# A change to a kernel

A Trainium2 kernel in Tile. Each change is traced through the code before it is run; then its result is given, and at the end why.

## The inputs

From the reference program:

~~~python
D_MODEL = 1024
BATCH = 1
SEQ = 512
DEPTH = 2
CHUNK = 64
N_MIXERS = 2
N_MAMBA = (DEPTH + 1) // 2
N_RWKV = DEPTH // 2
N_VRES = max(N_RWKV - 1, 0)
D_FF = 2816
FFN_HALF = 0.5
NORM_EPS = 1e-6
N_NORMS = 6
M_EXPAND = 2
M_D_INNER = M_EXPAND * D_MODEL
M_HEADDIM = 64
M_HEADS = M_D_INNER // M_HEADDIM
M_GROUPS = 8
M_HPG = M_HEADS // M_GROUPS
M_D_STATE = 128
M_D_CONV = 4
M_CONV_DIM = M_D_INNER + 2 * M_GROUPS * M_D_STATE
M_D_IN_PROJ = M_D_INNER + M_CONV_DIM + M_HEADS
M_DT_MIN = 0.001
M_DT_MAX = 0.1
M_NORM_EPS = 1e-5
R_HEAD = 64
R_HEADS = D_MODEL // R_HEAD
R_DECAY_LORA = 64
R_AAA_LORA = 64
R_MV_LORA = 32
R_GATE_LORA = 128
R_N_SHIFT = 6
R_LNX_EPS = 64e-5
R_L2_EPS = 1e-12
kernel_name = "hybrid_mamba2_rwkv7_macaron_sandwich"
_first_inputs = setup_inputs
_narrow_inputs = setup_inputs
~~~

The reference program's inputs, by name, type and shape:

~~~text
x: float32 [1, 512, 1024]
norms: float32 [2, 6, 1024]
ffn_w_in: float32 [2, 2, 1024, 5632]
ffn_w_out: float32 [2, 2, 2816, 1024]
m_in_proj: float32 [1, 1024, 6176]
m_conv_w: float32 [1, 4, 4096]
m_conv_b: float32 [1, 4096]
m_dt_bias: float32 [1, 32]
m_A_log: float32 [1, 32]
m_D: float32 [1, 32]
m_norm_w: float32 [1, 2048]
m_out_proj: float32 [1, 2048, 1024]
r_mix: float32 [1, 6, 1024]
r_w_rkv: float32 [1, 3, 1024, 1024]
r_w_o: float32 [1, 1024, 1024]
r_w0: float32 [1, 1024]
r_w1: float32 [1, 1024, 64]
r_w2: float32 [1, 64, 1024]
r_a0: float32 [1, 1024]
r_a1: float32 [1, 1024, 64]
r_a2: float32 [1, 64, 1024]
r_v0: float32 [0, 1024]
r_v1: float32 [0, 1024, 32]
r_v2: float32 [0, 32, 1024]
r_g1: float32 [1, 1024, 128]
r_g2: float32 [1, 128, 1024]
r_k_k: float32 [1, 1024]
r_k_a: float32 [1, 1024]
r_r_k: float32 [1, 16, 64]
r_lnx_w: float32 [1, 1024]
r_lnx_b: float32 [1, 1024]
~~~

## The kernel

This version passes the check below. Parts that the changes do not touch are left out, as marked.

~~~python
from contextlib import ExitStack
from itertools import chain
import numpy as np
import concourse.bass as bass
import concourse.bacc as bacc
import concourse.tile as tile
from concourse import mybir
from concourse.bass_utils import run_bass_kernel_spmd
F32 = mybir.dt.float32
F32R = mybir.dt.float32r
I32 = mybir.dt.int32
AF = mybir.ActivationFunctionType
ALU = mybir.AluOpType
ORDERED = {mybir.EngineType.Activation, mybir.EngineType.DVE, mybir.EngineType.Pool}
PSUM = bass.MemoryType.PSUM
DRAM = bass.MemoryType.DRAM
P = 128
T = 512
HT = 256
HALF = (slice(0, 256), slice(256, 512))
SLAB = 1024
D = 1024
KD = D // P
DFF = 2816
KF = DFF // P
EPS = 1e-6
MG = 8
MH = 32
MEPS = 1e-5
V_NORM = 0
V_CW = 96
V_CB = V_CW + 128
V_D = V_CB + 32
V_NW = V_D + 16
V_DT = V_NW + 16
V_AL = V_DT + 1
V_MIX = V_AL + 32
V_W0 = V_MIX + 48
V_A0 = V_W0 + 8
V_KK = V_A0 + 8
V_KA = V_KK + 8
V_RK = V_KA + 8
V_LW = V_RK + 8
V_LB = V_LW + 8
V_END = V_LB + 8
C_ID, C_ONE, C_TRI = 0, 128, 256
C_END = 384
R_SCAN, R_AB, R_G, R_BO, R_CM, R_SEL = 0, 512, 640, 1024, 1152, 1280
R_END = 1536
NP = 8
DECAY = float(np.exp(-0.5))
REPS = 64e-5
def step(g, n=1):
    for _ in range(n):
        next(g, None)
class Stream:
    def __init__(self, nc, raw, split, aps, ahead=6, split_ahead=4):
        self.nc, self.raw, self.split, self.aps = nc, raw, split, aps
        self.loaded, self.parts = [], []
        self.pos = 0
        self.lo_eng = nc.vector
        self.ahead, self.split_ahead = ahead, split_ahead
        self.limit = len(aps)
        self.hold = False
    def _load(self, upto):
        while len(self.loaded) < min(upto + 1, self.limit):
            ap = self.aps[len(self.loaded)]
            n = ap.shape[-1]
            t = self.raw.tile([P, SLAB], F32, tag="raw", name=f"raw{len(self.loaded)}")
            self.nc.sync.dma_start(t[:, :n], ap)
            self.loaded.append((t, n))
    def _split(self, upto):
        while len(self.parts) < min(upto + 1, self.limit):
            i = len(self.parts)
            self._load(i)
            t, n = self.loaded[i]
            hi = self.split.tile([P, SLAB], F32R, tag="whi", name=f"whi{i}")
            lo = self.split.tile([P, SLAB], F32R, tag="wlo", name=f"wlo{i}")
            self.nc.scalar.copy(hi[:, :n], t[:, :n])
            self.lo_eng.tensor_tensor(out=lo[:, :n], in0=t[:, :n], in1=hi[:, :n].bitcast(F32), op=ALU.subtract)
            self.parts.append((hi, lo))
    def pause_after(self, n):
        self.limit = self.pos + n
    def resume(self):
        self.limit = len(self.aps)
        self._load(self.pos + 3)
    def prefetch(self, i=None):
        i = self.pos - 1 if i is None else i
        self._load(i if self.hold else i + self.ahead)
        self._split(i if self.hold else i + self.split_ahead)
    def load_ahead(self, n):
        self._load(self.pos - 1 + n)
    def get(self):
        i = self.pos
        self.pos += 1
        self.prefetch(i)
        return self.parts[i]
class Stage:
    TAIL = 4
    def __init__(self, t, gi, scale):
        self.t, self.nc, self.gi, self.scale = t, t.nc, gi, scale
    def slabs(self):
        raise NotImplementedError
    def pre_x(self, hf, k):
        t, sl = self.t, HALF[hf]
        if hf == 0:
            if k == 0:
                self.x, self.sqs = [], []
                self.rs = t.slot("rs")
            self.x.append((t.slot("xh", F32R), t.slot("xl", F32R)))
        g = t.vec[:, self.gi * 8 + k: self.gi * 8 + k + 1]
        xh, xl = self.x[k]
        self.nc.scalar.mul(xh[:, sl], t.h[k][:, sl], g)
        t.stt(xl[:, sl], t.h[k][:, sl], g, xh[:, sl].bitcast(F32), ALU.mult, ALU.subtract)
    def ready(self, hf):
        self.sqs.append(self.t.squares(hf, 4))
    def early(self, hf):
        return iter(())
    def rms_rows(self, hf):
        t = self.t
        t.row_sums(self.sqs[hf], 2)
        r = t.row_rstd(2, 1.0 / D, EPS)
        yield
        self.nc.scalar.copy(self.rs[:, HALF[hf]], t.row_spread(r, 2))
        yield
    def head(self, hf):
        raise NotImplementedError
    def start(self):
        for hf in range(2):
            for k in range(KD):
                self.pre_x(hf, k)
            self.ready(hf)
            for _ in self.head(hf):
                pass
    def update(self, hf, k, z):
        h = self.t.h[k][:, HALF[hf]]
        self.t.tt(h, h, z, ALU.add, self.nc.gpsimd if k % 2 else self.nc.vector)
        self.pre_x(hf, k)
    def body(self, nxt):
        raise NotImplementedError
class Trunk:
    def __init__(self, ctx, tc, ins, out, plan=("ffn0", "mamba", "ffn1", "ffn2", "rwkv", "ffn3")):
        nc = self.nc = tc.nc
        self.tc, self.ins = tc, ins
        self.const = ctx.enter_context(tc.tile_pool(name="const", bufs=1))
        self.small = ctx.enter_context(tc.tile_pool(name="small", bufs=4))
        self.ps = ctx.enter_context(tc.tile_pool(name="ps", bufs=8, space=PSUM))
        self.dram = ctx.enter_context(tc.tile_pool(name="dram", bufs=1, space=DRAM))
        raw = ctx.enter_context(tc.tile_pool(name="raw", bufs=4))
        split = ctx.enter_context(tc.tile_pool(name="split", bufs=8))
        self.slots = ctx.enter_context(tc.tile_pool(name="slots", bufs=56))
# ... lines 152 to 154 left out
        self.stream = Stream(nc, raw, split, [ap for s in stages for ap in s.slabs()])
        self.h = [self.slot("h") for _ in range(KD)]
        x = ins["x"].rearrange("p (k t) -> p k t", k=KD)
        self.vec = self.const.tile([P, V_END], F32, tag="vec", name="vec")
        self.cst = self.const.tile([P, C_END], F32, tag="cst", name="cst")
        nc.scalar.dma_start(self.vec[:, :V_CW], ins["vec"][:, :V_CW])
        for hf in range(2):
# ... lines 162 to 165 left out
        nc.sync.dma_start(self.cst, ins["cst"])
        nc.sync.dma_start(self.vec[:, V_CW:], ins["vec"][:, V_CW:])
        self.ident = self.cst[:, C_ID:C_ID + P]
        self.ones = self.cst[:, C_ONE:C_ONE + P]
# ... lines 170 to 173 left out
        first.start()
        for i, st in enumerate(stages):
            st.body(stages[i + 1] if i + 1 < len(stages) else Output(self, out))
    def slot(self, name, dtype=F32):
        return self.slots.tile([P, T], dtype, tag="s", name=name)
    def bank(self, name):
        return self.ps.tile([P, T], F32, tag="ps", name=name)
    def mm(self, out, lhsT, rhs, start, stop=True):
        self.nc.tensor.matmul(out, lhsT, rhs, start=start, stop=stop, skip_group_check=True)
    def mm3(self, out, w, x, start, stop):
        self.mm(out, w[0], x[0], start, False)
        self.mm(out, w[0], x[1], False, False)
        self.mm(out, w[1], x[0], False, stop)
    def parts(self, t):
        hh, hl = self.slot("hh", F32R), self.slot("hl", F32R)
        self.nc.scalar.copy(hh, t)
        self.nc.vector.tensor_tensor(out=hl, in0=t, in1=hh.bitcast(F32), op=ALU.subtract)
        return hh, hl
    def tt(self, out, a, b, op, eng=None):
        (eng or self.nc.vector).tensor_tensor(out=out, in0=a, in1=b, op=op)
    def stt(self, out, a, s, b, op0, op1):
        self.nc.vector.scalar_tensor_tensor(out=out, in0=a, scalar=s, in1=b, op0=op0, op1=op1)
    def rsqrt(self, y, x):
        nc = self.nc
        p, n = x.shape
        t = self.small.tile([P, 64], F32, tag="rs_t", name="rs_t")[:p, :n]
        g = self.small.tile([P, 64], F32, tag="rs_g", name="rs_g")[:p, :n]
# ... lines 201 to 209 left out
    def new_rs(self):
        self.rs_bank = self.bank("rs_bank")
    def row_sums(self, ssq, nb, acc=None):
        acc = self.rs_bank if acc is None else acc
        for b in range(nb):
            for j, s in enumerate(ssq):
                self.mm(acc[:, b:b + 1], s[:, b * P:(b + 1) * P], self.ones[:, 0:1],
                        start=(b == 0 and j == 0), stop=(j == len(ssq) - 1))
    def row_rstd(self, nb, mean, eps, acc=None):
        acc = self.rs_bank if acc is None else acc
        ms = self.small.tile([P, 32], F32, tag="ms", name="ms")[:, :nb]
        self.nc.vector.tensor_scalar(out=ms, in0=acc[:, :nb], scalar1=mean, scalar2=eps, op0=ALU.mult, op1=ALU.add)
        r = self.small.tile([P, 32], F32, tag="rr", name="rr")[:, :nb]
        self.rsqrt(r, ms)
        return r
    def row_spread(self, r, nb, rb=None):
        rb = self.rs_bank[:, HT:] if rb is None else rb
        for b in range(nb):
            self.mm(rb[:, b * P:(b + 1) * P], r[:, b:b + 1].broadcast_to([P, P]), self.ident, start=(b == 0))
        return rb
    def squares(self, hf, step, eng=None):
        res = []
        for k in range(KD):
            s2, h = self.slot("sq")[:, :HT], self.h[k][:, HALF[hf]]
            if k % 2 and not eng:
                self.tt(s2, h, h, ALU.mult)
            else:
                self.nc.scalar.square(s2, h)
            if k % step:
                self.tt(res[-1], res[-1], s2, ALU.add, eng or (self.nc.vector if hf else self.nc.gpsimd))
            else:
                res.append(s2)
        return res
    def out_phase(self, get, nk, gi, scale, nxt, side=None, wide=False):
        nc = self.nc
        mps = range(2) if wide else range(4)
        acc = [[self.bank(f"acc{hf}{mp}") for mp in mps] for hf in range(1 if side and not wide else 2)]
        side = side or iter(())
        def mm(hf, m, k, w, x):
            o = acc[hf][m // 2][:, (m % 2) * HT:(m % 2 + 1) * HT]
            c = (k % 2 * 4 + m % 4 if wide else m) * P
            self.mm3(o, [a[:, c:c + P] for a in w], [a[:, HALF[hf]] for a in x], k == 0 and m % 2 == 0, k == nk - 1)
        slab = lambda k: self.stream.get() if k % 2 == 0 or not wide else ws[-1]
        ws, xs, last = [], [], []
        tail = nk if len(acc) == 1 else 0 if wide else nxt.TAIL
        deep = tail == 8 < nk
        order = ExitStack()
        if wide:
            order.enter_context(self.tc.manual_schedule(engines=ORDERED))
        for k in range(nk):
            if deep and k == nk - tail:
                self.stream.pause_after(tail)
            if not deep or k < nk - tail:
                ws.append(slab(k))
            xs.append(get(k))
            if k < nk - tail:
                for m in range(2 * len(mps)):
                    for hf in range(2):
                        mm(hf, m, k, ws[-1], xs[-1])
                step(side)
            elif len(acc) == 1:
                for m in range(KD):
                    mm(0, m, k, ws[-1], xs[-1])
                    step(side)
        for _ in side:
            pass
        order.close()
        def products(hf, mp):
            for m in (2 * mp, 2 * mp + 1):
                for k in range(nk - tail, nk):
                    mm(hf, m, k, ws[k], xs[k])
        def across(hf, mps, ks=range(0 if wide else nk - tail, nk)):
            for k in ks:
                if k == len(ws):
                    ws.append(slab(k))
                for mp in mps:
                    for m in (2 * mp, 2 * mp + 1):
                        mm(hf, m, k, ws[k], xs[k])
        tg, sqs = [[], []], [[], []]
        def evac(hf, mp):
            a, sq = acc[hf][mp], self.slot("sq")
            nc.scalar.square(sq, a)
            if mp in (1, 2):
                self.tt(sqs[hf][0], sqs[hf][0], sq, ALU.add, nc.gpsimd)
            else:
                sqs[hf].append(sq)
            z = self.slot("tg")
            for j in range(2):
# ... lines 298 to 301 left out
        def norm(hf):
            self.row_sums([s[:, v] for s in sqs[hf] for v in HALF], 2)
            r = self.row_rstd(2, 1.0 / D / scale ** 2, EPS / scale ** 2)
            yield
# ... lines 306 to 310 left out
            for k in range(KD):
                nxt.update(hf, k, tg[hf][k // 2][:, HALF[k % 2]])
                if k % 2:
                    yield
            yield from nxt.early(hf)
        with self.tc.manual_schedule(engines=ORDERED):
# ... lines 317 to 335 left out
            else:
                if len(acc) == 1:
                    acc.append([self.bank(f"acc1{mp}") for mp in range(4)])
                for mp in range(4):
# ... lines 340 to 373 left out
            else:
# ... lines 375 to 386 left out
                for _ in nxt.head(1):
                    pass
            self.stream.hold = False
            self.stream.prefetch()
    def proj(self, outs, x, t0, n, m=P, step=P, first=True, side=None):
        for k in range(KD):
            for o, w, c in outs:
                self.mm3(o, [a[:, c + k * step: c + k * step + m] for a in w], [a[:, t0:t0 + n] for a in x[k]],
                         first and k == 0, k == KD - 1)
            if side and k in (3, 7):
                next(side, None)
class Output(Stage):
    def __init__(self, t, out):
        self.t, self.nc = t, t.nc
        self.o = out.rearrange("p (k t) -> p k t", k=KD)
    def update(self, hf, k, z):
        self.t.tt(z, z, self.t.h[k][:, HALF[hf]], ALU.add, self.nc.gpsimd if k % 2 else self.nc.vector)
        (self.nc.sync if k % 2 else self.nc.scalar).dma_start(self.o[:, k, HALF[hf]], z)
    def ready(self, hf):
        pass
    def head(self, hf):
        return iter(())
    def rms_rows(self, hf):
        return iter(())
class Ffn(Stage):
    HEAD = 2
    def slabs(self):
        f = {0: 0, 4: 1, 6: 2, 10: 3}[self.gi]
        return [self.t.ins["win"][f, j] for j in range(2 * KF)] + [self.t.ins["wout"][f, j] for j in range(KF)]
    def head(self, hf):
        t = self.t
        if hf == 0:
            self.hw = [t.stream.get() for _ in range(2 * self.HEAD)]
            self.hb, self.hid = [], {}
        banks = [t.bank("head") for _ in range(self.HEAD)]
        self.hb.append(banks)
        for k in range(KD):
            for j in range(self.HEAD):
                for i in range(2):
                    ms = slice(k * P, (k + 1) * P)
                    t.mm3(banks[j][:, HALF[i]], [a[:, ms] for a in self.hw[2 * j + i]],
                          [a[:, HALF[hf]] for a in self.x[k]], k == 0 and i == 0, k == KD - 1)
            yield
    def start(self):
        t = self.t
        t.stream.hold = True
        self.hb, self.hid, self.hw = [[t.bank("head") for _ in range(self.HEAD)] for _ in HALF], {}, []
        def tile(hf, m):
            for k in range(KD):
                t.mm3(self.hb[hf][m // 2][:, HALF[m % 2]], [a[:, k * P:(k + 1) * P] for a in self.hw[m]],
                      [a[:, HALF[hf]] for a in self.x[k]], k == 0 and m % 2 == 0, k == KD - 1)
        for hf in range(2):
            for k in range(KD):
                self.pre_x(hf, k)
                if hf == 0 and k in (1, 7):
                    self.hw.append(t.stream.get())
            for m in range(2):
                tile(hf, m)
        for m in range(2, 2 * self.HEAD):
            self.hw.append(t.stream.get())
            for hf in range(2):
                tile(hf, m)
        self.ready(0)
        self.ready(1)
        t.stream.hold = False
        t.stream.prefetch()
    def gate(self, j, sl, n, gu):
        t = self.t
        g, u = t.slot("g")[:, :n], t.slot("u")[:, :n]
        if j not in self.hid:
            self.hid[j] = t.slot("hid")
        t.tt(g, gu[0], self.rs[:, sl], ALU.mult)
        self.nc.scalar.activation(g, g, AF.Silu)
        t.tt(u, gu[1], self.rs[:, sl], ALU.mult)
        t.tt(self.hid[j][:, sl], g, u, ALU.mult)
    def body(self, nxt):
        t = self.t
        def gates(hf):
            for j in range(self.HEAD):
                b = self.hb[hf][j]
                self.gate(j, HALF[hf], HT, [b[:, HALF[0]], b[:, HALF[1]]])
        for _ in self.rms_rows(0):
            pass
        gates(0)
        rows = self.rms_rows(1)
        for j in range(self.HEAD, KF):
            gu = []
            for i in range(2):
                gu.append(t.bank("gu"))
                t.proj([(gu[i], t.stream.get(), 0)], self.x, 0, T)
                if j == self.HEAD:
                    step(rows)
# ... lines 479 to 484 left out
class Mamba(Stage):
    def slabs(self):
        ins = self.t.ins
        return [ins["mdt"]] + [ins["min"][j] for j in range(48)] + [ins["mout"][j] for j in range(16)]
    def head(self, hf):
        t = self.t
        if hf == 0:
            self.hw = [t.stream.get() for _ in range(4)]
            self.dtb, self.xb, self.hb = t.bank("dt"), t.bank("x0"), []
        b = t.bank("head")
        self.hb.append(b)
        for k in range(KD):
            x = [a[:, HALF[hf]] for a in self.x[k]]
            t.mm3(self.dtb[:MH, HALF[hf]], [a[:, k * MH:(k + 1) * MH] for a in self.hw[0]], x,
                  k == 0 and hf == 0, k == KD - 1)
            for i in range(2):
                t.mm3(b[:, HALF[i]], [a[:, k * P:(k + 1) * P] for a in self.hw[1 + i]], x,
                      k == 0 and i == 0, k == KD - 1)
            t.mm3(self.xb[:, HALF[hf]], [a[:, k * P:(k + 1) * P] for a in self.hw[3]], x,
                  k == 0 and hf == 0, k == KD - 1)
            yield
    def softplus(self, out, x, n):
        t, nc = self.t, self.nc
        sm = lambda nm: t.small.tile([P, P], F32, tag="sp_" + nm, name=nm, bufs=1)[:, :n]
# ... lines 509 to 521 left out
    def body(self, nxt):
        t, nc = self.t, self.nc
        vec, rs = t.vec, self.rs
        sm = lambda nm: t.small.tile([P, P], F32, tag="m_" + nm, name=nm, bufs=1)
        rows_d = t.dram.tile([2, MH, T], F32, tag="mrows", name="mrows")
        yn_d = t.dram.tile([2 * MG, P, T], F32, tag="myn", name="myn")
# ... lines 528 to 530 left out
        def conv(raws):
            a = [t.slot("conv") for _ in raws]
            w = lambda ti, j: vec[:, V_CW + ti * 4 + j: V_CW + ti * 4 + j + 1]
            for z, (raw, ti) in zip(a, raws):
                nc.scalar.activation(z, raw, AF.Identity, scale=w(ti, 3), bias=vec[:, V_CB + ti: V_CB + ti + 1])
            yield
            for z, (raw, ti) in zip(a, raws):
                for s in (1, 2, 3):
                    t.stt(z[:, s:], raw[:, :T - s], w(ti, 3 - s), z[:, s:], ALU.mult, ALU.add)
# ... lines 540 to 543 left out
        def scaled(bank):
            r = t.slot("raw")
            t.tt(r, bank, rs, ALU.mult)
            return r
        def start():
            yield
            for hf in range(2):
                t.row_sums(self.sqs[hf], 2, t.rs_bank[:, 2 * hf:])
            r = t.row_rstd(4, 1.0 / D, EPS)
            yield
# ... lines 554 to 559 left out
            for i in range(2):
                for hf in range(2):
                    t.tt(raw0[i][:, HALF[hf]], self.hb[hf][:, HALF[i]], rs[:, HALF[hf]], ALU.mult)
            bc = conv([(raw0[0], 16), (raw0[1], 24)])
            next(bc)
# ... lines 565 to 576 left out
            t.mm(pa[:, :P], t.tri, da, True)
            t.mm(pa[:, P:2 * P], t.ones, da, False)
            for c in range(4):
                t.mm(pr[:MH, c * P:(c + 1) * P], da[:, c * MH:(c + 1) * MH], t.tri, c == 0)
            ar, er = t.slot("ar"), t.slot("er")
            nc.vector.tensor_copy(ar[:MH], pr[:MH])
            nc.sync.dma_start(rows_d[0], ar[:MH])
            nc.scalar.activation(er[:MH], pr[:MH], AF.Exp)
            nc.sync.dma_start(rows_d[1], er[:MH])
            nc.vector.tensor_copy(acum, pa[:, :P])
            t.tt(ee, pa[:, P:2 * P], acum, ALU.subtract)
# ... lines 588 to 600 left out
        def load(g):
            rows[g], erows[g] = [], []
            for h in range(4 * g, 4 * g + 4):
                for i, lst in ((0, rows), (1, erows)):
                    lst[g].append(t.slot("row"))
                    nc.sync.dma_start(lst[g][-1], rows_d[i, h:h + 1, :].broadcast_to([P, T]))
        def ssd(g, Bf, Cf, x0, x1, z0, z1):
            heads = range(4 * g, 4 * g + 4)
            hs = slice(4 * g, 4 * g + 4)
            rw, er = rows.pop(g), erows.pop(g)
            v4 = lambda z: z.rearrange("p (c i) -> p c i", c=4)
            pb, pcb = t.bank("BT"), t.bank("CB")
# ... lines 613 to 622 left out
            for cp in range(2):
                px = t.bank("xT")
                for c in range(2):
                    for q, xf in enumerate((x0, x1)):
                        nc.tensor.transpose(px[:, (2 * c + q) * P:(2 * c + q + 1) * P],
                                            xf[:, (2 * cp + c) * P:(2 * cp + c + 1) * P], t.ident)
# ... lines 629 to 634 left out
                xe.append(b)
            for hl, h in enumerate(heads):
                r = rw[hl]
                for c in range(4):
                    nc.vector.tensor_scalar(out=r[:, c * P:(c + 1) * P], in0=r[:, c * P:(c + 1) * P],
                                            scalar1=acum3[:, c, h:h + 1], scalar2=0.0, op0=ALU.subtract, op1=ALU.min)
                nc.scalar.activation(r, r, AF.Exp)
            for r, e in zip(rw, er):
                t.tt(e, e, Cf, ALU.mult, nc.gpsimd)
                t.tt(r, r, cb, ALU.mult)
# ... lines 645 to 657 left out
            yield
            ys, sqs = [], []
            for q, (xf, zf) in enumerate(((x0, z0), (x1, z1))):
                py = t.bank("y")
                for c in range(4):
                    for part in range(2):
                        if part and not c:
                            continue
                        for hh in range(2):
# ... lines 667 to 671 left out
                            else:
                                t.mm(o, st[c - 1][:, hl * 64:hl * 64 + 64], er[hl][:, c * P:(c + 1) * P], False)
                y = t.slot("y")
                t.stt(y, xf, vec[:, V_D + 2 * g + q: V_D + 2 * g + q + 1], py, ALU.mult, ALU.add)
                t.tt(y, y, zf, ALU.mult, nc.gpsimd)
                s2 = t.slot("sq")
                nc.scalar.square(s2, y)
                ys.append(y)
                sqs.append(s2)
            if g + 1 < MG:
                load(g + 1)
            t.tt(sqs[0], sqs[0], sqs[1], ALU.add, nc.gpsimd)
            yield
            ga = t.bank("g_acc")
            t.row_sums([sqs[0]], 4, ga)
            r = t.row_rstd(4, 1.0 / 256, MEPS, ga)
            yield
            rb = t.row_spread(r, 4, t.bank("g_rb"))
            for q in range(2):
                nw = vec[:, V_NW + 2 * g + q: V_NW + 2 * g + q + 1]
                t.stt(ys[q], ys[q], nw, rb, ALU.mult, ALU.mult)
                nc.sync.dma_start(yn_d[2 * g + q], ys[q])
            yield
        def project(side=None):
            o = t.bank("pj")
            t.proj([(o, t.stream.get(), 0)], self.x, 0, T, side=side)
            return o
        yl, yp = [], []
        def ahead(loads, parts):
            for k in range(len(yl), min(loads, 2 * MG)):
                yl.append(t.slot("yn"))
                nc.sync.dma_start(yl[k], yn_d[k])
            for k in range(len(yp), min(parts, 2 * MG)):
                yp.append(t.parts(yl[k]))
                yl[k] = None
        order = ExitStack()
        order.enter_context(t.tc.manual_schedule(engines=ORDERED))
        t.stream.lo_eng = nc.gpsimd
        first = start()
        next(first)
        last = project(first)
        o = project(first)
        for _ in range(2):
            first.send(last)
            last, o = o, project()
        back = ssd(0, *first.send(last))
        step(back)
        feats = {1: []}
        for n in range(7, 6 * MG + 1):
# ... lines 721 to 726 left out
            if s == 5:
                for i in (4, 5):
                    nc.scalar.activation(feats[g][i], feats[g][i], AF.Silu)
                for _ in back:
                    pass
                back = ssd(g, *feats.pop(g))
                feats[g + 1] = []
            if g > 1 or s == 5:
                step(back)
            if n >= 6 * MG - 2:
                ahead(n - 6 * MG + 4, n - 6 * MG + 3)
            if n < 6 * MG:
                o = project()
            if g == 1 and s < 5:
                step(back)
            if s in (1, 3):
                *_, (feats[g][s - 1], feats[g][s]) = conv([(feats[g][i], 16 + 8 * i + g if i < 2 else 2 * g + i - 2)
                                                         for i in (s - 1, s)])
        def get(k):
            ahead(k + 5, k + 3)
            return yp[k]
        def rest():
            for s in (1, 2, 3, 2):
                next(back)
                for _ in range(s):
                    yield
            yield from back
        t.out_phase(get, 2 * MG, self.gi + 1, self.scale, nxt, side=rest(), wide=True)
class Rwkv(Stage):
    HEAD = 4
    MORE = 2
    TAIL = 8
    def slabs(self):
        ins = self.t.ins
        k, r, v = ([ins["rkrv"][8 * m + j] for j in range(8)] for m in range(3))
        (w1, a1, g1), (w2a2, g2) = ([ins[n][j] for j in range(c)] for n, c in (("rl1", 3), ("rl2", 2)))
        return k + [w1, a1, w2a2] + r + v + [g1] + [g2] + [ins["rwo"][j] for j in range(8)]
    def pre_x(self, hf, k):
        pass
    def rms_rows(self, hf):
        return iter(())
    def ready(self, hf):
        pass
    def early(self, hf):
        t = self.t
        sq = t.squares(hf, 4, self.nc.vector)
        if hf == 0:
            self.om = t.small.tile([P, 48], F32, tag="om", name="om", bufs=1)
            self.nc.vector.tensor_scalar(out=self.om, in0=t.vec[:, V_MIX:V_MIX + 48], scalar1=-1.0, scalar2=1.0,
                                         op0=ALU.mult, op1=ALU.add)
        yield
        t.row_sums(sq, 2)
        self.r = t.row_rstd(2, 1.0 / D, EPS)
        yield
    def mix(self, i, sl, xs, head=False):
        t, nc, prev = self.t, self.nc, None
        a, b = max(sl.start, 1), sl.stop
        def split(k, m, x):
            nc.scalar.copy(x[0][:, sl], m[:, sl])
            t.tt(x[1][:, sl], m[:, sl], x[0][:, sl].bitcast(F32), ALU.subtract,
                 nc.gpsimd if head or k % 3 != 2 else nc.vector)
        for k in range(KD):
            c, u, m = i * 8 + k, self.u[k], t.slot("xm")
            if len(xs) <= k:
                xs.append((t.slot("xmh", F32R), t.slot("xml", F32R)))
            if k % 2 or head:
                nc.scalar.mul(m[:, sl], u[:, sl], self.om[:, c:c + 1])
            else:
                nc.vector.tensor_scalar(out=m[:, sl], in0=u[:, sl], scalar1=self.om[:, c:c + 1], scalar2=None, op0=ALU.mult)
            t.stt(m[:, a:b], u[:, a - 1:b - 1], t.vec[:, V_MIX + c:V_MIX + c + 1], m[:, a:b], ALU.mult, ALU.add)
            if prev:
                split(*prev)
            prev = k, m, xs[k]
            yield
        split(*prev)
    def head(self, hf):
        t = self.t
        sl = HALF[hf]
        if hf == 0:
            self.hw = []
            self.u = [t.slot("u") for _ in range(KD)]
            self.xk, self.pk = [], []
        rb = t.row_spread(self.r, 2, t.bank("rows")[:, :HT])
        mx = self.mix(2, sl, self.xk, True)
        for k in range(KD):
            t.stt(self.u[k][:, sl], t.h[k][:, sl], t.vec[:, self.gi * 8 + k: self.gi * 8 + k + 1], rb, ALU.mult, ALU.mult)
            next(mx)
            if hf == 0 and k == 1:
                for i in range(self.HEAD):
                    t.stream.lo_eng = self.nc.gpsimd if i == 2 else self.nc.vector
                    self.hw.append(t.stream.get())
            yield
            if k:
                self.keys(hf, k - 1)
                yield
        next(mx, None)
        self.keys(hf, KD - 1)
        yield
        if hf == 0:
            for i in range(self.MORE):
                t.stream.lo_eng = self.nc.gpsimd
                self.hw.append(t.stream.get())
                t.stream.lo_eng = self.nc.vector
                for k in range(KD):
                    self.keys(hf, k, self.HEAD + i)
                yield
    def keys(self, hf, k, i=None):
        t, sl = self.t, HALF[hf]
        for j in range(len(self.hw)) if i is None else (i,):
            if len(self.pk) <= j:
                self.pk.append(t.bank("pk"))
            t.mm3(self.pk[j][:, sl], [a[:, k * P:(k + 1) * P] for a in self.hw[j]], [a[:, sl] for a in self.xk[k]],
                  hf == 0 and k == 0, k == KD - 1)
    def body(self, nxt):
        t, nc = self.t, self.nc
        vec = t.vec
        ps = lambda i, v: vec[:, v + i: v + i + 1]
        ls = lambda z, c: z[:, c * 64:(c + 1) * 64]
        h_d = t.dram.tile([KD, P, T], F32, tag="rh", name="rh")
        k_d = t.dram.tile([NP, P, T], F32, tag="rk", name="rk")
        gd = t.dram.tile([P, 4, NP, P], F32, tag="rgd", name="rgd")
        td = t.dram.tile([P, 2, 32, 32], F32, tag="rtd", name="rtd")
        rd = t.dram.tile([P, 32, 32], F32, tag="rrd", name="rrd")
        ard = t.dram.tile([4, 2, P, 4, 256], F32, tag="rard", name="rard")
        bkd = t.dram.tile([4, 2, P, 4, 256], F32, tag="rbkd", name="rbkd")
        rc = []
        for j in range(3):
            z = t.slot("rc")
            nc.sync.dma_start(z, t.ins["rcst"][:, j * T:(j + 1) * T])
            rc.append(z)
        for k in range(KD):
            nc.sync.dma_start(h_d[k], t.h[k])
        scan_mask = rc[0]
        m_ab, m_g = rc[1][:, 0:P], rc[1][:, P:P + 256]
        bones, cmat, sel = rc[2][:, 0:P], rc[2][:, P:2 * P], rc[2][:, 2 * P:2 * P + 2]
        sm = lambda nm, n: t.small.tile([P, n], F32, tag=nm, name=nm, bufs=1)
        hka, ka1, hwa = sm("hka", 8), sm("ka1", 8), sm("hwa", 16)
        nc.vector.tensor_scalar(out=hka, in0=vec[:, V_KA:V_KA + 8], scalar1=0.5, scalar2=None, op0=ALU.mult)
        nc.vector.tensor_scalar(out=ka1, in0=hka, scalar1=-1.0, scalar2=1.0, op0=ALU.mult, op1=ALU.add)
        nc.vector.tensor_scalar(out=hwa, in0=vec[:, V_W0:V_W0 + 16], scalar1=0.5, scalar2=None, op0=ALU.mult)
        epc = t.small.tile([P, NP, 8], F32, tag="epc", name="epc", bufs=1)
        kss = sm("kss", 64)
        t.stream.split_ahead = 3
        t.stream.pause_after(29 - len(self.pk))
        def col_sums(acc, j, sq, nb, first):
            for b in range(nb):
                c = 2 * (nb * j + b)
                t.mm(acc[:, c:c + 2], sq[:, b * P:(b + 1) * P], sel, first and b == 0)
        def head_rows(out, r, j, nb):
            for b in range(nb):
                for h in range(2):
                    c = 2 * (nb * j + b) + h
                    t.mm(out[h * 64:h * 64 + 64, b * P:(b + 1) * P], r[:, c:c + 1].broadcast_to([P, 64]),
                         t.ident, b == 0)
            return out
        def key_out(i, bank):
            k, sq = t.slot("k"), t.slot("sq")
            nc.scalar.copy(k, bank)
            nc.scalar.activation(sq, bank, AF.Square, scale=ps(i, V_KK))
            nc.sync.dma_start(k_d[i], k)
            return sq
        def project(x):
            o = t.bank("pj")
            t.proj([(o, t.stream.get(), 0)], x, 0, T)
            return o
        def low(out, x, first, last):
            w = t.stream.get()
            for k in range(KD):
                t.mm3(out, [a[:, k * P:(k + 1) * P] for a in w], x[k], first and k == 0, last and k == KD - 1)
        xw, xa, x, xv, xg = [], [], [], [], []
        allt = slice(0, T)
        mx = chain(self.mix(1, allt, xw), self.mix(4, allt, xa), self.mix(0, allt, x))
        sqs = {i: key_out(i, self.pk[i]) for i in range(len(self.pk))}
        kacc = t.bank("kacc")
        pw = t.bank("lora")
        for i in range(len(self.pk), KD):
            o = project(self.xk)
            for j in list(sqs):
                col_sums(kacc, j, sqs.pop(j), 4, j == 0)
            step(mx, 5)
            sqs[i] = key_out(i, o)
        low(pw, xw, True, False)
        col_sums(kacc, 7, sqs.pop(7), 4, False)
        step(mx, 7)
        low(pw, xa, False, True)
        step(mx, 3)
        hid = t.slot("lh")
        nc.scalar.activation(hid[0:64], pw[0:64], AF.Tanh)
        nc.scalar.copy(hid[64:P], pw[64:P])
        wah = t.parts(hid)
        nc.vector.tensor_scalar(out=kss, in0=kacc[:, :64], scalar1=1e-24, scalar2=None, op0=ALU.max)
        kr_n = sm("krn", 64)
        t.rsqrt(kr_n, kss)
        step(mx, 10)
        w2a2 = t.stream.get()
        abd = []
        for tag in ("whi", "wlo"):
            z = t.stream.split.tile([P, SLAB], F32, tag=tag, name="abd")
            nc.gpsimd.memset(z, 0.0)
            abd.append(z)
        def lora2(rows, i):
            o = t.bank("lora2")
            t.mm3(o, [a[rows, i * P:(i + 1) * P] for a in w2a2], [a[rows, :] for a in wah], True, True)
            return o
        c8 = lambda z: z.rearrange("p (c t) -> p c t", c=8)
        qs = lambda z: z.rearrange("p (q s t) -> p q s t", q=4, s=2)
        near = lambda z: z.rearrange("p (q s t) -> p q s t", q=4, s=4)[:, :, 1:3, :]
        far = lambda z: z.rearrange("p (q s t) -> p q s t", q=4, s=4)[:, :, ::3, :]
        st, ks = {}, {}
        def load_k(i):
            ks[i] = t.slot("k")
            nc.sync.dma_start(ks[i], k_d[i])
        def rates(i):
            lw, la = lora2(slice(0, 64), i), lora2(slice(64, P), i)
            st[i] = [t.slot("sg"), t.slot("al"), t.slot("ep"), head_rows(t.bank("hrow"), kr_n, i, 4)]
            sg, al = st[i][:2]
            nc.scalar.activation(sg, lw, AF.Tanh, scale=0.5, bias=hwa[:, i:i + 1])
            nc.scalar.activation(al, la, AF.Tanh, scale=0.5, bias=hwa[:, 8 + i:9 + i])
        def decay(i):
            sg, al, e, _ = st[i]
            nc.vector.tensor_scalar(out=sg, in0=sg, scalar1=1.0, scalar2=None, op0=ALU.add)
            nc.vector.tensor_tensor_scan(out=sg, data0=scan_mask, data1=sg, initial=0.0, op0=ALU.mult, op1=ALU.add)
            nc.scalar.activation(e, sg, AF.Exp, scale=-0.5 * DECAY)
            nc.scalar.activation(sg, sg, AF.Exp, scale=0.5 * DECAY)
        def operands(i):
            en, al, e, rows = st.pop(i)
            k = ks.pop(i)
            ar = t.stream.split.tile([P, SLAB], F32, tag="whi", name="ars")
            bk = t.stream.split.tile([P, SLAB], F32, tag="wlo", name="bks")
# ... lines 956 to 973 left out
        def finish_ops(i, pr):
            ar, bk, e = st[i]
            t.tt(far(ar), qs(pr), qs(e), ALU.mult)
            for d, z in ((ard, ar), (bkd, bk)):
                nc.sync.dma_start(d[:, i // 4, :, i % 4, :].transpose([1, 0, 2]), z.rearrange("p (q x) -> p q x", q=4))
        def gram(i):
            bk, bd = st.pop(i)[1], abd[i % 2]
            pm = t.bank("gram")
            for c in range(8):
                c2, cq = c % 2, c // 2
                t.mm(pm[c2 * 64:c2 * 64 + 64, cq * P:(cq + 1) * P], near(bk)[:, cq, c2, :], bd[:, c * P:(c + 1) * P], cq == 0)
            return pm
        def keep(i, pm):
            gs = t.slot("gs")
            c4 = lambda z: z.rearrange("p (c t) -> p c t", c=4)
            t.tt(c4(gs), c4(pm), m_ab.unsqueeze(1).broadcast_to([P, 4, P]), ALU.mult)
            nc.sync.dma_start(gd[:, :, i, :], c4(gs))
        def invert():
            am = [t.slot("am") for _ in range(4)]
            gsrc = gd.rearrange("(c b s) q i (h t) -> c b (q i h) s t", c=2, b=2, h=2)
            for c2 in range(2):
                for bb in range(2):
                    for j in range(2):
                        dst = am[2 * bb + j][c2 * 64:c2 * 64 + 64, :].rearrange("p (s t) -> p s t", s=16)
                        nc.sync.dma_start(dst, gsrc[c2, bb][:, j * 16:(j + 1) * 16, bb * 32:bb * 32 + 32])
            yield
            tm = [t.stream.raw.tile([P, 32, 32], F32, tag="raw", name="tm") for _ in range(2)]
# ... lines 1001 to 1015 left out
            for b in range(2):
                nc.sync.dma_start(td[:, b], tm[b])
            rt = [t.slot("rt") for _ in range(2)]
            for j in range(2):
                nc.scalar.copy(rt[j].rearrange("p (t s) -> p t s", t=16), tm[0][:, :, j * 16:(j + 1) * 16].transpose([0, 2, 1]))
                nc.sync.dma_start(rd[:, j * 16:(j + 1) * 16, :], rt[j].rearrange("p (t s) -> p t s", t=16))
        ident = t.ident
        arb, tz, sb = [], [], []
        def buffers(gq):
            z2 = [t.stream.split.tile([P, SLAB], F32, tag=tag, name="arb") if gq else
                  t.stream.raw.tile([P, SLAB], F32, tag="raw", name="arb") for tag in ("whi", "wlo")]
            arb.append([z2[j // 2][:, (j % 2) * T:(j % 2 + 1) * T] for j in range(4)])
            tz.append([t.slot("tz") for _ in range(2)])
            sb.append(t.slot("S"))
            for z in z2 + tz[-1] + sb[-1:]:
                nc.gpsimd.memset(z, 0.0)
# ... lines 1032 to 1035 left out
        def load(cq, gq):
            un = units[cq, gq] = {"ar": [], "bk": []}
            for j in range(2):
                for nm, src in (("ar", ard), ("bk", bkd)):
                    z = t.slot(nm)
                    nc.sync.dma_start(z.rearrange("p (i x) -> p i x", i=2), src[cq, gq, :, 2 * j:2 * j + 2, :])
                    un[nm].append(z)
            for il in range(4):
                for h in range(2):
                    hp = slice(64 * h, 64 * h + 64)
                    nc.sync.dma_start(arb[gq][il][hp].rearrange("p (c h t) -> p c h t", c=2, h=2)[:, :, h, :],
                                      ard[cq, gq, hp, il, :].rearrange("p (c t) -> p c t", c=2))
        def inverses(cq, gq):
            tzz = tz[gq]
            r11 = units[cq, gq]["r11"] = t.slot("r11")
            for c2 in range(2):
                ha = 1 - c2
                for bb in range(2):
                    dst = tzz[c2][ha * 64 + bb * 32:ha * 64 + bb * 32 + 32].rearrange("p (j t) -> p j t", j=8)
                    nc.sync.dma_start(dst[:, :, bb * 32:bb * 32 + 32],
                                      tsrc[c2, cq, gq * 4:gq * 4 + 4, :, bb].rearrange("i h s t -> s (i h) t"))
                nc.sync.dma_start(r11[ha * 64:ha * 64 + 32, :256].rearrange("p (j t) -> p j t", j=8),
                                  rsrc[c2, cq, gq * 4:gq * 4 + 4].rearrange("i h s t -> s (i h) t"))
        def prep(cq, gq):
            un = units[cq, gq]
            ar, bk, bd, tzz = un["ar"], un.pop("bk"), arb[gq], tz[gq]
            un["tz"] = tzz
            gs = []
            g4 = [t.stream.split.tile([P, SLAB], F32, tag="whi" if gq else "wlo", name="G") for _ in range(2)]
# ... lines 1065 to 1144 left out
        inv = iter(())
        mx = chain(self.mix(3, allt, xv), self.mix(5, allt, xg))
        load_k(0)
        for n in range(2 * NP):
# ... lines 1149 to 1157 left out
            t.stream.lo_eng = nc.gpsimd if NP - 2 <= n < 2 * NP - 1 else nc.vector
            o = project(x if n < NP else xv)
            if 1 <= n <= NP:
                pm = gram(n - 1)
            if 3 <= n < NP:
                step(mx, 2)
            if 1 <= n <= NP:
                keep(n - 1, pm)
            if n < NP:
                pr = o
            else:
                if n == NP:
                    inv = invert()
                    step(inv)
                    step(mx, 8)
                else:
                    step(inv, 5)
# ... lines 1175 to 1185 left out
        for _ in inv:
# ... lines 1187 to 1196 left out
        def advance(cq, gq):
# ... lines 1198 to 1202 left out
            for c2 in range(2):
# ... lines 1204 to 1213 left out
                for j in range(8):
                    t.mm(xy[ha, hcol(j)], gs[j // 2][:, gcol(j, 1 - c2)], sav[:, hcol(j)], False)
                xs = t.slot("xs")
                nc.scalar.copy(xs, xy)
# ... lines 1218 to 1230 left out
                for j in range(8):
                    t.mm(xy[hr, hcol(j)], gs[j // 2][:, gcol(j, c2)], sav[:, hcol(j)], False)
                nc.scalar.copy(yt[hr], xy[hr])
                yield 1 + c2
# ... lines 1235 to 1241 left out
        xo = []
        g2 = t.stream.get()
        def finish(hf):
            sl = HALF[hf]
            acc = t.bank("vacc")
            for gq in range(2):
                for il in range(4):
                    i = 4 * gq + il
                    sq = t.slot("sq")[:, :HT]
                    nc.scalar.square(sq, ys[i][:, sl])
                    col_sums(acc, i, sq, 2, i == 0)
                    if il % 2:
                        yield
            ms, r = (t.small.tile([P, 32], F32, tag=nm, name=nm) for nm in ("ms", "rr"))
            nc.vector.tensor_scalar(out=ms, in0=acc[:, :32], scalar1=1.0 / 64, scalar2=REPS, op0=ALU.mult, op1=ALU.add)
            t.rsqrt(r, ms)
            yield
            for i in range(NP):
                y = ys[i][:, sl]
                b = t.bank("fin")
                t.mm3(b[:, :HT], [a[:, i * P:(i + 1) * P] for a in g2], [a[:, sl] for a in gh], True, True)
                t.tt(y, y, head_rows(b[:, HT:], r, i, 2), ALU.mult)
                nc.vector.tensor_scalar(out=y, in0=y, scalar1=ps(i, V_LW), scalar2=ps(i, V_LB), op0=ALU.mult, op1=ALU.add)
                t.tt(y, y, vs[i][:, sl], ALU.add, nc.gpsimd)
                t.tt(y, y, b[:, :HT], ALU.mult)
                if hf:
                    split(i, sl)
                yield
        def split(i, sl):
            nc.scalar.copy(xo[i][0][:, sl], ys[i][:, sl])
            t.tt(xo[i][1][:, sl], ys[i][:, sl], xo[i][0][:, sl].bitcast(F32), ALU.subtract)
        us = [(cq, gq) for cq in range(4) for gq in range(2)]
        ys = [t.slot("y") for _ in range(NP)]
        for _ in first:
            pass
        fin = finish(0)
        for j in range(NP - 1):
            if j + 2 < NP:
                load(*us[j + 2])
            if j:
                inverses(*us[j + 1])
            side = prep(*us[j + 1]) if j else second
            for n in advance(*us[j]):
                step(side, n)
                if j >= 4:
                    step(fin)
        t.stream.resume()
        for _ in fin:
            pass
        for i in range(NP):
            xo.append((t.slot("xmh", F32R), t.slot("xml", F32R)))
            split(i, HALF[0])
        def last():
            yield from advance(*us[-1])
            yield from finish(1)
            for k in range(KD):
                t.h[k] = t.slot("h")
                nc.sync.dma_start(t.h[k], h_d[k])
            t.stream.split_ahead = 4
        t.out_phase(lambda k: xo[k], KD, self.gi + 1, self.scale, nxt, side=last())
def layouts(inputs):
    f = lambda n: np.asarray(inputs[n])
    a = {}
    a["x"] = f("x")[0].T.reshape(KD, P, T).transpose(1, 0, 2).reshape(P, KD * T)
    a["win"] = f("ffn_w_in").reshape(4, KD, P, 2, KF, P).transpose(0, 4, 3, 2, 1, 5).reshape(4, 2 * KF, P, KD * P)
    a["wout"] = f("ffn_w_out").reshape(4, KF, P, D)
    w = f("m_in_proj")[0]
    a["mdt"] = w[:, 6144:].reshape(KD, P, MH).transpose(1, 0, 2).reshape(P, KD * MH)
    tiles = w[:, :6144].reshape(KD, P, 48, P).transpose(2, 1, 0, 3)
    order = []
    for g in range(MG):
        order += [32 + g, 40 + g, 16 + 2 * g, 17 + 2 * g, 2 * g, 2 * g + 1]
    a["min"] = tiles[order].reshape(48, P, KD * P)
    a["mout"] = f("m_out_proj")[0].reshape(8, 2, P, 2, T).transpose(3, 0, 2, 1, 4).reshape(16, P, D)
    col = lambda v, n: v.reshape(n, P).T
    dtb = np.zeros((P, 1), np.float32)
    dtb[:MH, 0] = f("m_dt_bias")[0]
    a["vec"] = np.concatenate([
        f("norms").reshape(12, KD, P).transpose(2, 0, 1).reshape(P, 96),
        f("m_conv_w")[0].reshape(4, 32, P).transpose(2, 1, 0).reshape(P, 128),
        col(f("m_conv_b")[0], 32),
        col(np.repeat(f("m_D")[0], 64), 16),
        col(f("m_norm_w")[0], 16),
        dtb,
        np.repeat(f("m_A_log"), P, axis=0),
        f("r_mix")[0].reshape(6, KD, P).transpose(2, 0, 1).reshape(P, 48),
        *[col(f(n)[0].reshape(-1), 8) for n in ("r_w0", "r_a0", "r_k_k", "r_k_a", "r_r_k", "r_lnx_w", "r_lnx_b")],
    ], axis=1)
    sl = lambda v: v.reshape(KD, P, -1).transpose(1, 0, 2).reshape(P, -1)
    z = np.zeros((D, 64), np.float32)
    a["rl1"] = np.stack([sl(np.concatenate(v, axis=1)) for v in ((f("r_w1")[0], z), (z, f("r_a1")[0]), (f("r_g1")[0],))])
    a["rl2"] = np.stack([np.concatenate([f("r_w2")[0], f("r_a2")[0]], axis=0), f("r_g2")[0]])
    w = f("r_w_rkv")[0][[1, 0, 2]]
    a["rkrv"] = w.reshape(3, KD, P, 8, P).transpose(0, 3, 2, 1, 4).reshape(24, P, KD * P)
    a["rwo"] = f("r_w_o")[0].reshape(8, P, D)
    i, j = np.arange(P)[:, None] % 64, np.arange(P)[None, :] % 64
    one = lambda m: m.astype(np.float32)
    strict, incl, same = one(i < j), one(i <= j), np.kron(np.eye(2), np.ones((64, 64))).astype(np.float32)
    c = np.zeros((P, R_END), np.float32)
    c[:, R_SCAN:R_SCAN + T] = one(np.arange(T) % 64 != 0)
    c[:, R_AB:R_AB + P] = strict
    c[:, R_G:R_G + 256] = np.concatenate([incl[:, :64], strict, incl[:, :64]], axis=1)
    c[:, R_BO:R_BO + P] = same
    c[:, R_CM:R_CM + P] = np.eye(P) - same / 64
    c[:, R_SEL:R_SEL + 2] = same[:, ::64]
    a["rcst"] = c
    a["cst"] = np.concatenate([
        np.eye(P, dtype=np.float32), np.ones((P, P), np.float32), np.triu(np.ones((P, P), np.float32)),
    ], axis=1)
    return {k: np.ascontiguousarray(v) for k, v in a.items()}
def kernel(**inputs):
    nc = bacc.Bacc("TRN2", target_bir_lowering=False, num_devices=1)
    arrays = layouts(inputs)
    ins = {k: nc.dram_tensor(f"in_{k}_dram", v.shape, mybir.dt.from_np(v.dtype), kind="ExternalInput").ap()
           for k, v in arrays.items()}
    out = nc.dram_tensor("out_0_dram", (P, KD * T), F32, kind="ExternalOutput").ap()
    with tile.TileContext(nc) as tc, ExitStack() as ctx:
        Trunk(ctx, tc, ins, out)
    r = run_bass_kernel_spmd(nc, [{f"in_{k}_dram": v for k, v in arrays.items()}], core_ids=[0])
    o = r.results[0]["out_0_dram"].reshape(P, KD, T).transpose(2, 1, 0).reshape(1, T, D)
    return np.ascontiguousarray(o)
~~~

## The check

Each version is built for the chip and then run in the instruction-level simulator with its race detector on. The run must end, and the outputs must be finite and agree with the reference within bounds. A version can fail by a data race, a semaphore race, a deadlock, NaN or inf, wrong values, a read of memory that it has not written, or a refusal by the build. The simulator fills memory that was never written with NaN and refuses most reads of bytes that still belong to an earlier tile. Tile gives a tile its slot at its first write; tiles of one tag take their slots in the order in which the code first writes them, while other ready work may be reordered; a deadlock over slots is found when the kernel is built.

## Change 1, to the kernel above

~~~diff
--- before.py
+++ after.py
@@ -771,9 +771,12 @@
         t = self.t
         sq = t.squares(hf, 4, self.nc.vector)
         if hf == 0:
+            self.h_d = t.dram.tile([KD, P, T], F32, tag="rh", name="rh")
             self.om = t.small.tile([P, 48], F32, tag="om", name="om", bufs=1)
             self.nc.vector.tensor_scalar(out=self.om, in0=t.vec[:, V_MIX:V_MIX + 48], scalar1=-1.0, scalar2=1.0,
                                          op0=ALU.mult, op1=ALU.add)
+        for k in range(KD):
+            self.nc.sync.dma_start(self.h_d[k][:, HALF[hf]], t.h[k][:, HALF[hf]])
         yield
         t.row_sums(sq, 2)
         self.r = t.row_rstd(2, 1.0 / D, EPS)
@@ -842,7 +845,6 @@
         vec = t.vec
         ps = lambda i, v: vec[:, v + i: v + i + 1]
         ls = lambda z, c: z[:, c * 64:(c + 1) * 64]
-        h_d = t.dram.tile([KD, P, T], F32, tag="rh", name="rh")
         k_d = t.dram.tile([NP, P, T], F32, tag="rk", name="rk")
         gd = t.dram.tile([P, 4, NP, P], F32, tag="rgd", name="rgd")
         td = t.dram.tile([P, 2, 32, 32], F32, tag="rtd", name="rtd")
@@ -854,8 +856,6 @@
             z = t.slot("rc")
             nc.sync.dma_start(z, t.ins["rcst"][:, j * T:(j + 1) * T])
             rc.append(z)
-        for k in range(KD):
-            nc.sync.dma_start(h_d[k], t.h[k])
         scan_mask = rc[0]
         m_ab, m_g = rc[1][:, 0:P], rc[1][:, P:P + 256]
         bones, cmat, sel = rc[2][:, 0:P], rc[2][:, P:2 * P], rc[2][:, 2 * P:2 * P + 2]
@@ -896,18 +896,22 @@
         xw, xa, x, xv, xg = [], [], [], [], []
         allt = slice(0, T)
         mx = chain(self.mix(1, allt, xw), self.mix(4, allt, xa), self.mix(0, allt, x))
-        sqs = {i: key_out(i, self.pk[i]) for i in range(len(self.pk))}
+        w, sqs = [t.stream.get() for _ in range(len(self.pk), KD)], []
+        for i, b in enumerate(self.pk):
+            step(mx)
+            sqs.append(key_out(i, b))
+        pk = [t.bank("pk") for _ in w]
+        t.proj([(b, z, 0) for b, z in zip(pk, w)], self.xk, 0, T)
         kacc = t.bank("kacc")
+        for j, sq in enumerate(sqs):
+            col_sums(kacc, j, sq, 4, j == 0)
+        step(mx, KD - len(sqs))
         pw = t.bank("lora")
-        for i in range(len(self.pk), KD):
-            o = project(self.xk)
-            for j in list(sqs):
-                col_sums(kacc, j, sqs.pop(j), 4, j == 0)
-            step(mx, 5)
-            sqs[i] = key_out(i, o)
         low(pw, xw, True, False)
-        col_sums(kacc, 7, sqs.pop(7), 4, False)
-        step(mx, 7)
+        for i, b in enumerate(pk, len(sqs)):
+            step(mx, 2)
+            col_sums(kacc, i, key_out(i, b), 4, False)
+        step(mx, 4)
         low(pw, xa, False, True)
         step(mx, 3)
         hid = t.slot("lh")
@@ -1296,7 +1300,7 @@
             yield from finish(1)
             for k in range(KD):
                 t.h[k] = t.slot("h")
-                nc.sync.dma_start(t.h[k], h_d[k])
+                nc.sync.dma_start(t.h[k], self.h_d[k])
             t.stream.split_ahead = 4
         t.out_phase(lambda k: xo[k], KD, self.gi + 1, self.scale, nxt, side=last())
 def layouts(inputs):
~~~

### Trace

1. The diff, in order.
- `early`: allocates the DRAM tile `self.h_d` (tag "rh") when `hf == 0`, and issues eight sync-queue DMAs per half, `self.h_d[k][:, HALF[hf]]` from `t.h[k][:, HALF[hf]]`.
- `body`: drops the local `h_d` and its eight full-width stores.
- `body`, key section: takes two slabs first (`w`), interleaves `step(mx)` with `key_out`, takes two "pk" banks, and runs one `proj` over both. Then come `kacc`, the column sums, `step(mx, KD - len(sqs))`, `pw`, `low` on `xw`, the last two keys with `step(mx, 2)` each, `step(mx, 4)` and `low` on `xa`.
- `last`: reloads from `self.h_d`.

2. Does `self.h_d` hold every byte before the reload, under the right name? `norm(hf)` runs `nxt.update(hf, k, ...)` for all k, then `yield from nxt.early(hf)`. `Stage.update` adds into `t.h[k][:, HALF[hf]]`, so half hf is final when the DMAs are emitted. Half 0 covers columns 0 to 255 and half 1 covers 256 to 511, each for k = 0..7, so the [8, 128, 512] tile is complete. Shapes are [128, 256] on both sides, DRAM from SBUF, on the SP queue, which is legal. The tile is created at hf 0, before the half-1 use. The reload depends on both half stores through the tile's access history, from which Tile generates the semaphores. No remaining printed use of the old `h_d` is seen. This part closes.

3. How many banks and slabs exist when `body` starts? In `head(0)`, at k == 1, `HEAD` = 4 slabs are fetched, and `keys` makes four "pk" banks. After the k loop, `MORE` = 2 slabs add two. `head(1)` then writes the other half of the six. So `len(self.pk)` = 6, and `range(6, 8)` gives two slabs, k6 and k7. `pause_after(29 - 6)` leaves 23 slabs: 2 + 3 + 8 + 8 + 1 + 1 = 23, which agrees with `slabs`. The order of gets is k6, k7, w1 (in `low`), a1 (in `low`), w2a2, as `slabs` lists them. This closes.

4. PSUM: can the ring of eight banks lock? Six old pk banks plus two new pk banks make eight. `kacc` needs a ninth, thus the release of an old one, such as `pk[0]`. Its last readers are the copy and the Square activation in `key_out(0, ...)`, emitted before `proj` and independent of `kacc`. `pw` then needs another, and `pk[1]` is freed likewise by `key_out(1, ...)`. No cycle appears. The two new banks are each started at k == 0 with `first and k == 0`. In separate banks, the two `first_mm` flags do not clear one another's bits.

5. `kacc` accumulation: `col_sums(kacc, j, sq, 4, j == 0)` sets start only for j = 0, b = 0. Column pairs are c = 2 * (4j + b): 0 to 7 for j = 0, 40 to 47 for j = 5, 48 to 55 for j = 6, 56 to 63 for j = 7. The Trainium skill's PSUM page says a matmul without `first_mm` overwrites where the bit is clear, and these columns are disjoint, so one start suffices. `low(pw, ...)` starts in another bank. `enumerate(pk, len(sqs))` gives i = 6 and 7. `key_out(6, b)` uses `ps(6, V_KK)` and stores `k_d[6]`, as before. This closes.

6. The mix generator feeds `low`. The order inside `mix` is: create `m`, append a new pair to `xs`, compute `m`, then `if prev: split(*prev)`, then `prev = k, m, xs[k]`, then `yield`. After the loop comes `split(*prev)`. So the n-th `next` splits index n - 2: the first call splits nothing, the second splits 0, and the eighth splits 6. Index 7 is split only by the ninth call, which leaves the first generator and enters the second one inside `chain`.

7. Count in the old code before `low(pw, xw, True, False)`: two loop trips of `step(mx, 5)` give 10 calls. Ten is at least nine, so `xw[7]` is split. Then `step(mx, 7)` makes 17 before `low(pw, xa, ...)`. The second generator's eight yields are calls 9 to 16, and call 17 splits `xa[7]`. Both counts meet the requirement.

8. Count in the new code: six calls of `step(mx)` in the `enumerate(self.pk)` loop, then `KD - len(sqs)` = 8 - 6 = 2. The total is 8. Call 1 computes `m` for k = 0. Call 4 computes k = 3 and splits 2. Call 8 computes k = 7, appends `xw[7] = (xmh, xml)`, splits 6, and yields with `prev` = 7. Is `xw[7]` written by anything else before `low`? Its only writers are `nc.scalar.copy(x[0][:, sl], ...)` and the subtract into `x[1][:, sl]`, both inside `split`. No printed line between the eighth call and `low` advances `mx`: only `pw = t.bank("lora")` stands there. The list has eight entries, so no index error shows the gap.

9. The read: `low` loops `for k in range(KD)` and at k = 7 issues `t.mm3(out, ..., x[7])`. That is three matmuls with moving operands `xmh` and `xml` of index 7, [128, 512] each. At this point in the program neither tile has a write. Tile takes dependencies from access history in trace order, so the later split (call 9, in the `step(mx, 2)` for i = 6) cannot become the producer; it follows the read. The tile has not even been given a slot, since that happens at its first write. The matmul therefore reads memory never written.

10. Is the second `low` better? After `low(pw, xw)`: `step(mx, 2)` twice makes 12, `step(mx, 4)` makes 16. Call 16 computes `xa` index 7 and splits 6; call 17 is needed. So `low(pw, xa, False, True)` reads unwritten `xa[7]` in the same way. Both places are one call short. The later `step(mx, 3)` and `step(mx, 10)` reach 29, past the 25 needed to finish the third mix, so `x` itself is complete.

11. Remaining places: the "sq" and "k" slots, and the xm pairs, move only in order. `xk` is read by the single `proj` and then freed. A slot total over 56 cannot be formed with `out_phase` and `norm` partly left out, and nothing printed shows a cycle.

12. Weighing: the DRAM move, banks, sums and slab order close. The fault at `low(pw, xw, True, False)` is certain on every schedule, because it lies in the traced program and not in timing. It is met first, with `xa[7]` second. If the read were let through, the filled memory would give NaN in `pw`, but the read of unwritten tiles itself comes earlier. The forecast is a failure by a read of never-written memory.

Verdict before the run: it reads memory that it has not written, or goes out of bounds (chance of passing: 3 in 100).

### Result

The version read memory that it had not written, or went out of bounds.

~~~text
RuntimeError: Attempt to read data for sbuf tensor xmh_14881 (id: 1888) accessed memory that's potentially conflicting with
  - xml_14195 (line 178, 
~~~

## Trying a fix

Steps 8 and 9 found it: `xmh_14881` fits the hi part of `xw[7]`, and `xml_14195` the earlier tile on those bytes; the message is cut there. `low` needs nine calls. The added one also lifts step 10's count to seventeen, so this single line mends both reads.

~~~diff
--- before.py
+++ after.py
@@ -906,5 +906,5 @@
         for j, sq in enumerate(sqs):
             col_sums(kacc, j, sq, 4, j == 0)
-        step(mx, KD - len(sqs))
+        step(mx, KD + 1 - len(sqs))
         pw = t.bank("lora")
         low(pw, xw, True, False)
~~~

Nine calls now precede `low` on `xw`, and 9 + 2 + 2 + 4 = 17 precede `low` on `xa`; the total becomes 30, as in the passing kernel. The ninth call brings at most one more `xm` slot before the first `low`. `kacc` and `pw` still wait only for banks that earlier `key_out` calls free. What remains is a slot cycle or a left-out use of `h_d`, and neither looks likely. Chance of passing: 88 in 100.

The patched version passed the check.

The run confirms that the count is enough in the simulator; the patched version was not run on a chip. The patch cures the fault, since index 7 is split before each `low`. It keeps the change whole and gives up only the shorter lead of eight calls. The forecast counts one more `xm` slot, but the ninth call also brings the first writes of the `xw[7]` pair ahead of `low`. The count before the second `low` was not tested alone.

## Why change 1 failed

The rule that decides it comes from the code. `mix` calls `split` for an index only on the call after the one that made its `m`, so a consumer of all eight pairs needs one call more than there are entries. Tile orders accesses as they are traced, so a read placed before its write waits for no writer. Before the change, the two trips of `step(mx, 5)` protected the first `low`, and `step(mx, 7)` the second. On a chip the failing version would issue the matmuls with no wait on the write, so `pw` would likely take another tile's bytes (not run).

The trace in hindsight. The forecast was right. Steps 6 to 9 decided it. Step 10's second short count holds for the failing version; the patched version makes 17 calls there.

Too strong: step 12, "the filled memory would give NaN in `pw`". The message speaks of bytes in conflict with another tile, so that tile's contents are the likely value there, and NaN does not follow. Likewise "memory never written" in step 9 and "never-written memory" in step 12 fit the tile, which was unwritten, but not its bytes, which by the message potentially belonged to another tile.

The patched version supports the closures of steps 2 to 5 on the simulator. Step 11 left the slot total open on left-out lines; the patched version was built and ran with the same pools.

To carry over. When a change re-counts how often a software-pipelined generator is advanced, count to the call that performs the delayed last write, not to the call that creates the last entry, before each consumer that reads the whole list.
